# A change to a kernel

A Trainium2 kernel in Tile. Each change is traced through the code before it is run; then its result is given, and at the end why.

## The inputs

From the reference program:

~~~python
D_MODEL = 1024
BATCH = 1
SEQ = 512
DEPTH = 4
N_META = 16
N_MIXERS = 3
N_A = (DEPTH + 2) // 3
N_B = (DEPTH + 1) // 3
N_C = DEPTH // 3
DN_ALPHA = (2.0 * DEPTH) ** 0.25
DN_BETA = (8.0 * DEPTH) ** -0.25
LN_EPS = 1e-5
RMS_EPS = 1e-6
MLA_HEADS = 16
MLA_NOPE = 128
MLA_ROPE = 64
MLA_V = 128
MLA_Q_RANK = 256
MLA_KV_RANK = 128
MLA_IN = MLA_Q_RANK + MLA_KV_RANK + MLA_ROPE
ROPE_BASE = 10000.0
Q_BLOCK = 128
RW_HEAD = 64
RW_HEADS = D_MODEL // RW_HEAD
RW_DECAY_LORA = 64
RW_A_LORA = 64
RW_GATE_LORA = 160
RW_GN_EPS = 64e-5
LRU_WIDTH = 1280
LRU_BLOCKS = 5
LRU_BLOCK = LRU_WIDTH // LRU_BLOCKS
LRU_C = 8.0
LRU_CONV = 4
LRU_CONV_LEFT = 2
D_FF = 2816
FFN_CONV = 3
FFN_CONV_LEFT = 1
kernel_name = 'hybrid_mla_rwkv7_rglru_encoder'
~~~

The reference program's inputs, by name, type and shape:

~~~text
x: float32 [1, 512, 1024]
positions: int32 [1, 512]
meta_tokens: float32 [16, 1024]
ln_g: float32 [4, 2, 1024]
ln_b: float32 [4, 2, 1024]
ffn_w_in: float32 [4, 1024, 5632]
ffn_conv_w: float32 [4, 3, 2816]
ffn_conv_b: float32 [4, 2816]
ffn_w_out: float32 [4, 2816, 1024]
mla_w_in: float32 [2, 1024, 448]
mla_q_norm: float32 [2, 256]
mla_w_q_up: float32 [2, 256, 3072]
mla_kv_norm: float32 [2, 128]
mla_w_kv_up: float32 [2, 128, 16, 256]
mla_w_o: float32 [2, 2048, 1024]
rw_mu: float32 [1, 6, 1024]
rw_w_rkv: float32 [1, 3, 1024, 1024]
rw_w0: float32 [1, 2, 1024]
rw_w1: float32 [1, 2, 1024, 64]
rw_w2: float32 [1, 2, 64, 1024]
rw_a0: float32 [1, 2, 1024]
rw_a1: float32 [1, 2, 1024, 64]
rw_a2: float32 [1, 2, 64, 1024]
rw_g1: float32 [1, 1024, 160]
rw_g2: float32 [1, 160, 1024]
rw_k_k: float32 [1, 1024]
rw_k_a: float32 [1, 1024]
rw_r_k: float32 [1, 1024]
rw_gn_g: float32 [1, 1024]
rw_gn_b: float32 [1, 1024]
rw_w_o: float32 [1, 1024, 1024]
lru_w_in: float32 [1, 1024, 2560]
lru_conv_w: float32 [1, 4, 1280]
lru_conv_b: float32 [1, 1280]
lru_gate_w: float32 [1, 2, 2, 5, 256, 256]
lru_gate_b: float32 [1, 2, 2, 1280]
lru_lambda: float32 [1, 2, 1280]
lru_w_o: float32 [1, 1280, 1024]
~~~

## The kernel

This version passes the check below. Parts that the changes do not touch are left out, as marked.

~~~python
from contextlib import ExitStack
import numpy as np
import concourse.bass as bass
import concourse.tile as tile
from concourse import mybir
F32 = mybir.dt.float32
F32R = mybir.dt.float32r
I32 = mybir.dt.int32
AF = mybir.ActivationFunctionType
ALU = mybir.AluOpType
PSUM = bass.MemoryType.PSUM
DRAM = bass.MemoryType.DRAM
D = 1024
SEQ = 512
META = 16
T = META + SEQ
HT = T // 2
CT = HT // 3
KD = D // 128
DEPTH = 4
ALPHA = (2.0 * DEPTH) ** 0.25
LN_EPS = 1e-5
D_FF = 2816
KF = D_FF // 128
GN_EPS = 64e-5
DECAY = float(np.exp(-0.5) / 2)
NW = SEQ // 64
LRU = 1280
KL = LRU // 128
HEADS = 16
Q_RANK = 256
KV_RANK = 128
ROPE = 64
RMS_EPS = 1e-6
SCALE = (128 + ROPE) ** -0.5
RING = 17 * 128
GRP = 256
MAGIC = 12582912.0
TWO_PI = 2.0 * np.pi
PI_1 = 6.28125
PI_2 = float(np.float32(np.round((TWO_PI - PI_1) * 2.0 ** 22) / 2.0 ** 22))
DEBUG = False
WARM = 0.85
GAP = 100.0
DEEP = 3
BURST = 1
NEED = 4300
FILL = 9000
TICK = 3413.0
SLACK = 0.0
LATENCY = dict(pe=dict(dve=196, act=197, pool=224), dve=dict(dve=127, act=128, pe=205, pool=155, dma=120),
               act=dict(act=150, dve=135, pe=216, pool=170, dma=120), pool=dict(pool=102, dve=74, act=100, pe=203, dma=70),
               dma=dict(pe=1000, dve=950, act=950, pool=983, dma=950))
SLACK_MLA = 20.0
AHEAD_MLA = dict(q=4.0, r=6.0, s=-1.0, v=2.0, o=-2.0, w=-4.0)
AHEAD = {'c': 0.0, 'b': 0.5, 'inv': 0.5, 'r1': -1.5, 'tb': 5, 'at': 3, 'a': 3, 'values': -0.5, 'pair': 1.5, 'bonus': -1, 'post': 3}
PI_3 = float(np.float32(TWO_PI - PI_1 - PI_2))
class Params:
    def __init__(self):
        self.at = {}
        self.n = 0
    def add(self, name, size):
        self.at[name] = (self.n, size // 128)
        self.n += size // 128
# ... lines 65 to 115 left out
        self.after = 650 + 4 * out.shape[0] * n / 360 if eng == "dma" else 0.0
class Eng:
    def __init__(self, key, engine):
        self.key, self.engine = key, engine
    def __getattr__(self, name):
        fn = getattr(self.engine, name)
        return lambda *args, **kw: Op(self.key, fn, name, args, kw)
class Streams:
    def __init__(self, nc, slack):
        self.slack = slack
        self.pe, self.dve, self.act = Eng("pe", nc.tensor), Eng("dve", nc.vector), Eng("act", nc.scalar)
        self.pool, self.dma = Eng("pool", nc.gpsimd), Eng("dma", nc.sync)
        self.free, self.seen, self.alias, self.slots, self.ends = {}, {}, {}, {}, set()
        self.warm, self.work, self.past, self.alone = None, 0.0, [(0.0, 0.0)], None
        self.count, self.streams, self.of = {}, [], {}
    def take(self, kind):
        return ("take", kind)
    def give(self, t):
        return ("give", t)
    def wait(self, *names):
        return ("wait", names)
    def spawn(self, name, gen, prio=0.0):
        return ("spawn", name, gen, prio)
    def only(self, on):
        return ("alone", on)
    def mark(self, name):
        return ("mark", name)
    def add(self, name, gen, prio=0.0):
        self.streams.append([name, gen, prio, next(gen, None)])
    def named(self, t, tag, bufs):
        n = self.count[tag] = self.count.get(tag, -1) + 1
        self.alias[t.tensor.name] = (tag, n % bufs)
        return t
    def later(self, ap, end):
        self.seen[self.region(ap)[0]] = [(0, 128, 0, 1 << 30, end, True, "dve")]
    def taken(self, kind, t):
        self.of[id(t)] = (kind, lambda: t, t)
    def slot(self, kind, make):
        self.slots.setdefault(kind, []).append(make)
    def region(self, ap):
        key = self.alias.get(ap.tensor.name, ap.tensor.name)
        if str(ap.space).endswith(bass.MemoryType.DRAM):
            return key, 0, 1, ap.offset, ap.offset + sum(s * (n - 1) for s, n in ap.ap) + 1
        (ps, pn), free = ap.ap[0], ap.ap[1:]
        p0, f0 = divmod(ap.offset, ps)
        lo = f0 + sum(min(0, s * (n - 1)) for s, n in free)
        hi = f0 + sum(max(0, s * (n - 1)) for s, n in free)
        return key, p0, p0 + pn, lo, hi + 1
    def ready(self, op):
        t = 0.0
        for aps, write in ((op.outs, True), (op.ins, False)):
            for ap in aps:
                key, p0, p1, lo, hi = self.region(ap)
                for q0, q1, a, b, end, w, eng in self.seen.get(key, ()):
                    if (write or w) and q0 < p1 and p0 < q1 and a < hi and lo < b:
                        t = max(t, end + LATENCY[eng].get(op.eng, 0.0))
        return t
# ... lines 173 to 179 left out
        for aps, write in ((op.ins, False), (op.outs, True)):
# ... lines 181 to 216 left out
    def send(self, s, value):
        try:
            s[3] = s[1].send(value)
        except StopIteration:
            s[3] = None
    def did(self, end, work):
        self.past.append((end, work))
        self.work += work
        while self.past[0][0] < end - TICK:
            self.work -= self.past.pop(0)[1]
    def fill(self, start):
        t = self.free.get("pe", 0.0)
        self.did(t, 0.0)
        while self.work < NEED if start - t < GAP else self.work < FILL:
            n = max(64, min(512, int(max((start - t) * 2.4 * WARM, NEED - self.work))) // 2 * 2)
            self.warm(n)
            t += n / 2.4
            self.did(t, n)
        self.free["pe"] = t
# ... lines 236 to 263 left out
class Kern:
    def __init__(self, ctx, tc, a):
# ... lines 266 to 268 left out
        pool = lambda name, bufs, **k: ctx.enter_context(tc.tile_pool(reuse_waits="tile", name=name, bufs=bufs, **k))
# ... lines 270 to 273 left out
        self.par = self.const.tile([128, self.pl.n], F32, name="par")
        nc.sync.dma_start(self.par, a["par"])
        self.ident = self.const.tile([128, 128], F32, name="ident")
        nc.sync.dma_start(self.ident, a["ident"])
        self.ones = self.const.tile([128, 2], F32, name="ones")
        nc.vector.memset(self.ones, 1.0)
        self.h = self.act.tile([128, KD, T], F32, name="h")
    def psum(self, es, mm, sm):
        self.mm = es.enter_context(self.tc.tile_pool(reuse_waits="tile", name="mm", bufs=mm, space=PSUM))
        self.sm = es.enter_context(self.tc.tile_pool(reuse_waits="tile", name="sm", bufs=sm, space=PSUM))
        self.psum2 = lambda: self.mm.tile([128, 2, 512], F32, name="mm", tag="mm")
        self.st = lambda: self.sm.tile([128, 512], F32, name="st", tag="st")
    def open_x(self):
        self.xs = ExitStack()
        xp = self.xs.enter_context(self.tc.tile_pool(reuse_waits="tile", name="xp", bufs=1))
        self.xhi = xp.tile([128, KD, T], F32R, name="xhi")
        self.xlo = xp.tile([128, KD, T], F32R, name="xlo")
    def open_w(self):
        self.ws = ExitStack()
        self.wp = self.ws.enter_context(self.tc.tile_pool(reuse_waits="tile", name="wp", bufs=4))
    def close(self):
        self.ws.close()
        self.xs.close()
    def finish(self, out):
        self.banks()
        self.late_stats()
        self.late_apply()
        self.banks(False)
        for m in range(KD):
            for t0, t1 in ((META, HT), (HT, T)):
                self.nc.sync.dma_start(out[:, m, t0 - META:t1 - META], self.h[:, m, t0:t1])
    def p(self, name, i=0):
        o, n = self.pl.at[name]
        return self.par[:, o + i:o + i + 1]
    def weights(self, src, cols, split=1):
        return self.weights_raw(src, cols, split)[1:]
    def twos(self, src, k0, n):
        got = {}
        def pieces(m):
            g = m // 2
            if g not in got:
                got[g] = self.weights(src[2 * g:2 * g + 2].rearrange("m p c -> p m c"), 2 * n * 128, 2)
            return [([w[:, (m % 2) * n * 128:(m % 2 + 1) * n * 128] for w in got[g]], k0, n)]
        return pieces
    def banks(self, on=True):
        if on and not self.bank:
            self.es_banks = ExitStack()
            pool = self.es_banks.enter_context(self.tc.tile_pool(reuse_waits="tile", name="banks", bufs=8, space=PSUM))
            self.bank = self.st = lambda: pool.tile([128, 512], F32, name="bank", tag="bank")
        elif not on and self.bank:
            self.es_banks.close()
            self.bank = None
    def weights_raw(self, src, cols, split=1):
        nc = self.nc
        raw = self.wp.tile([128, 1024], F32, name="wraw", tag="wraw", bufs=3)
        hi = self.wp.tile([128, 1024], F32R, name="whi", tag="whi")
        lo = self.wp.tile([128, 1024], F32R, name="wlo", tag="wlo")
        nc.sync.dma_start(raw[:, :cols].rearrange("p (m c) -> p m c", m=split) if split > 1 else raw[:, :cols], src)
        nc.scalar.copy(hi[:, :cols], raw[:, :cols])
        nc.vector.tensor_tensor(out=lo[:, :cols], in0=raw[:, :cols], in1=hi[:, :cols].bitcast(F32), op=ALU.subtract)
        return raw, hi, lo
    def split(self, hi, lo, src):
        nc = self.nc
        nc.scalar.copy(hi, src)
        nc.vector.tensor_tensor(out=lo, in0=src, in1=hi.bitcast(F32), op=ALU.subtract)
    def mm3(self, out, w, ws, x, xs, start, stop):
        nc = self.nc
        nc.tensor.matmul(out, lhsT=w[0][ws], rhs=x[0][xs], start=start, stop=False)
        nc.tensor.matmul(out, lhsT=w[0][ws], rhs=x[1][xs], start=False, stop=False)
        nc.tensor.matmul(out, lhsT=w[1][ws], rhs=x[0][xs], start=False, stop=stop)
    def lin(self, ps, pieces, x, halves):
        first, last = pieces[0][1], pieces[-1][1] + pieces[-1][2] - 1
        for w, k0, n in pieces:
            for j in range(n):
                k = k0 + j
                for half in halves:
                    s = slice(half * HT, (half + 1) * HT)
                    self.mm3(self.half(ps, half), w, (slice(None), slice(j * 128, (j + 1) * 128)),
                             *((x(k), (slice(None), s)) if callable(x) else (x, (slice(None), k, s))), k == first, k == last)
    def half(self, ps, half):
        return ps[half][:, :HT] if isinstance(ps, list) else ps[:, half, :HT]
    def two(self, ap):
        return ap.rearrange("p (h t) -> p h t", h=2)
    def rsqrt(self, v, shape):
        nc = self.nc
        y = self.tiny.tile(shape, F32, name="rs_y", tag="rs_y")
        t = self.tiny.tile(shape, F32, name="rs_t", tag="rs_t")
        nc.vector.tensor_scalar(out=y.bitcast(I32), in0=v.bitcast(I32), scalar1=-0.5, scalar2=1597463007.0,
                                op0=ALU.mult, op1=ALU.add)
        for _ in range(3):
            nc.vector.tensor_tensor(out=t, in0=y, in1=y, op=ALU.mult)
            nc.vector.scalar_tensor_tensor(out=t, in0=t, scalar=-0.5, in1=v, op0=ALU.mult, op1=ALU.mult)
            nc.vector.scalar_tensor_tensor(out=y, in0=t, scalar=1.5, in1=y, op0=ALU.add, op1=ALU.mult)
        return y
    def residual_out(self, ln, pieces_of, x, alpha=ALPHA, split=True, whole=0, room=None):
        nc = self.nc
        self.late = ExitStack()
        lp = self.late.enter_context(self.tc.tile_pool(reuse_waits="tile", name="late", bufs=1, side="right"))
        acc, ws, es = [None, lp.tile([128, 2, HT], F32, name="acc1")], {}, ExitStack()
        if room is None:
            tp = es.enter_context(self.tc.tile_pool(reuse_waits="tile", name="tmp", bufs=1))
            room = lambda tag, shape: tp.tile(shape, F32, name=tag, tag=tag, bufs=2)
# ... lines 376 to 394 left out
        for half in range(2):
# ... lines 396 to 404 left out
    def partial_out(self, pieces_of, x, alpha):
        for m in range(KD):
            self.partial(m, pieces_of(m), x, alpha)
    def partial(self, m, pieces, x, alpha):
        ps = [self.bank(), self.bank()]
        for half in range(2):
            self.lin(ps, pieces, x, [half])
            zt = self.h[:, m, half * HT:half * HT + HT]
            self.nc.vector.scalar_tensor_tensor(out=zt, in0=zt, scalar=alpha, in1=self.half(ps, half), op0=ALU.mult, op1=ALU.add)
    def late_stats(self):
        if self.pending:
            self.late_r = self.ln_stats(self.pending[1])
    def late_apply(self):
        if self.pending:
            self.ln_apply(self.pending[0], 1, self.ln_rows(self.late_r), self.pending[2])
            self.late.close()
            self.pending = None
    def ln_stats(self, acc):
        nc = self.nc
        st = self.st()
# ... lines 425 to 428 left out
        m2 = self.tiny.tile([CT, 3, 2], F32, name="m2", tag="m2")
        nc.vector.tensor_scalar(out=m2, in0=st[:CT, 0:6].rearrange("p (c q) -> p c q", q=2), scalar1=1.0 / D,
                                scalar2=None, op0=ALU.mult)
        v = self.tiny.tile([CT, 3], F32, name="v", tag="v")
# ... lines 433 to 435 left out
    def ln_rows(self, stats):
        m2, r = stats
        out = self.st(), self.st()
        for o, x in zip(out, (m2[:, :, 0:1], r.unsqueeze(2))):
            for c in range(3):
                self.nc.tensor.matmul(o[:, c * CT:(c + 1) * CT], lhsT=x[:, c].to_broadcast([CT, 128]),
                                      rhs=self.ident[:CT, :CT], start=True, stop=True)
        return out
# ... lines 444 to 446 left out
        bc, bc2 = rows
# ... lines 448 to 460 left out
    def products(self, src, n, pool):
        nc = self.nc
        tl = lambda name, dt, bufs, pool=self.wp: pool.tile([128, 1024], dt, name=name, tag=name, bufs=bufs)[:, :2 * n].rearrange("p (j c) -> p j c", j=2)
        src = src.rearrange("p (i j c) -> p i j c", i=2, j=2)
        def pair(x, cut=slice(0, 2)):
            hi, lo = tl("whi", F32R, 4), tl("wlo", F32R, 4)
            nc.scalar.copy(hi[:, cut], x[:, cut])
            nc.vector.tensor_tensor(out=lo[:, cut], in0=x[:, cut], in1=hi[:, cut].bitcast(F32), op=ALU.subtract)
            return [(hi[:, j], lo[:, j]) for j in range(2)[cut]]
# ... lines 470 to 482 left out
    def ffn(self, l, split=True):
        nc, a = self.nc, self.a
        with ExitStack() as es:
            self.banks()
            fp = es.enter_context(self.tc.tile_pool(reuse_waits="tile", name=f"ffn{l}", bufs=1))
# ... lines 488 to 490 left out
            ts = [fp.tile([128, 3, K2, HT], F32R, name=n) for n in ("thi", "tlo")]
            pairs = {1: [q[:, 0, 0] for q in xq], 2: [q[:, 1, 0] for q in xq], 3: [q[:, 1, 1] for q in xq],
                     5: [q[:, 0, 1] for q in xq], 6: [t[:, 0] for t in ts], 7: [t[:, 1] for t in ts], 4: [t[:, 2] for t in ts]}
            tmp = [fp.tile([128, K2, HT], F32, name=f"t{i}", tag=n, bufs=6) for i, n in enumerate(("phi", "plo") * 2)]
            def operand_sums():
                for e, e2, p, out, in0, in1 in SUMS:
                    for c in (slice(0, 2), slice(2, 4)):
                        e.tensor_tensor(out=out[:, c], in0=in0[:, c], in1=in1[:, c], op=ALU.subtract)
                        nc.scalar.copy(pairs[p][0][:, c], out[:, c])
                        e2.tensor_tensor(out=pairs[p][1][:, c], in0=out[:, c], in1=pairs[p][0][:, c].bitcast(F32), op=ALU.subtract)
            v, g = nc.vector, nc.gpsimd
            SUMS = ((g, v, 5, tmp[0], h[:, 0, 1], h[:, 0, 0]), (v, g, 6, tmp[1], h[:, 1, 1], tmp[0]),
                    (g, v, 7, tmp[2], h[:, 0, 1], h[:, 1, 1]), (v, g, 4, tmp[3], h[:, 1, 0], tmp[1]))
            live = {}
            def begin(key):
                if key not in live:
                    L = live[key] = dict(gen=self.products(a["ffn_in"][l, key[0] * 2 + key[1]], 512, fp))
                    L["w"] = next(L["gen"])
                    L["t"] = [fp.tile([128, T + 2], F32, name="gp", tag="gp", bufs=4) for _ in range(2)]
                    L["c"] = [[t[:, 1 + j * HT:1 + j * HT + HT] for j in range(2)] for t in L["t"]]
                    L["u"] = [fp.tile([128, HT], F32, name="pu", tag="pu", bufs=3) for _ in range(2)]
                return live[key]
            def product(key, p):
                L = begin(key)
# ... lines 515 to 537 left out
            first = [[fp.tile([128, T + 2], F32, name="gp", tag="gp", bufs=4) for j in range(2)] for kind in range(2)]
# ... lines 539 to 549 left out
            def pieces(m, ch):
                c, n = ch[0], ch[1] - ch[0]
                return [(self.weights(a["ffn_out"][l, m, :, 2 * c * 128:2 * ch[1] * 128], n * 256), 0, 2 * n)]
            def operand(ch, k):
                return [t[:, k % 2] for t in slots[ch[0] + k // 2]]
            ends = [3, 6, 9, 11]
            for i in range(KF // 2):
                cs = []
                for kind in (0, 1):
# ... lines 559 to 565 left out
                    for j in range(2):
                        f = 2 * i + j
                        if kind == 0:
# ... lines 569 to 571 left out
                            c = fp.tile([128, T], F32, name="cv", tag="cv", bufs=2)
# ... lines 573 to 579 left out
                        else:
                            c = cs[j]
                            nc.vector.tensor_tensor(out=c, in0=c, in1=dst[j][:, 1:T + 1], op=ALU.mult)
                            if j == 0:
                                slots.append([fp.tile([128, 2, T], F32R, name=n, tag=n, bufs=6) for n in ("phi", "plo")])
# ... lines 585 to 594 left out
            room = lambda name, shape: fp.tile(shape, F32, name=name, **(dict(tag="pu", bufs=3) if name == "sq" else dict(tag="gp", bufs=4)))
            self.residual_out((l, 1), self.twos(a["ffn_out"][l, :, :, c * 128:], 0, KF - c), lambda k: operand(ch, k), alpha=1.0, split=split, room=room)
    def rope_tables(self):
        nc, a = self.nc, self.a
        self.cos = self.const.tile([128, T], F32, name="cos")
        self.sin = self.const.tile([128, T], F32, name="sin")
        with self.tc.tile_pool(reuse_waits="tile", name="rope", bufs=1) as rp:
            col = rp.tile([128, 2], F32, name="rcol")
            nc.sync.dma_start(col, a["rope_cols"])
            pi = rp.tile([128, SEQ], I32, name="pi")
            nc.sync.dma_start(pi, a["pos"].to_broadcast([128, SEQ]))
            ang = rp.tile([128, T], F32, name="ang")
# ... lines 607 to 610 left out
            for out, turn, shift in ((self.sin, 0.0, 0.0), (self.cos, 0.25, np.pi / 2)):
                k = rp.tile([128, T], F32, name="k", tag="k")
                r = rp.tile([128, T], F32, name="r", tag="r")
# ... lines 614 to 624 left out
    def rotate(self, pool, ps):
        nc = self.nc
        u = pool.tile([128, T], F32, name="ru", tag="ru")
        w = pool.tile([128, T], F32, name="rw", tag="rw")
        for b in range(4):
            o = b ^ 1
            nc.scalar.copy(self.two(w[32 * b:32 * b + 32]), ps[32 * o:32 * o + 32, :, :HT])
        nc.vector.tensor_tensor(out=self.two(u), in0=self.two(self.cos), in1=ps[:, :, :HT], op=ALU.mult)
        nc.vector.tensor_tensor(out=w, in0=w, in1=self.sin, op=ALU.mult)
        return u, w
    def mla(self, l, j):
        nc, a = self.nc, self.a
        x = (self.xhi, self.xlo)
        with ExitStack() as es:
            self.banks()
            mp = es.enter_context(self.tc.tile_pool(reuse_waits="tile", name=f"mla{j}", bufs=1))
            w = [self.weights(a["mla_in"][j, m], 1024) for m in range(3)]
            t = [mp.tile([128, T], F32, name=f"c{m}", tag=tag) for m, tag in enumerate(("qnhi", "qnlo", "ckvn"))]
            sq = [mp.tile([128, T], F32, name=f"csq{m}", tag="p", bufs=4) for m in range(3)]
# ... lines 644 to 660 left out
            v = self.tiny.tile([CT, 2, 6], F32, name="v2", tag="v2")
# ... lines 662 to 670 left out
    def mla_attention(self, es, mp, l, j, t, r, w3):
        nc, a, tc, h = self.nc, self.a, self.tc, self.h
        sch = Streams(nc, SLACK_MLA)
        pe, ve, ac, po, dq = sch.pe, sch.dve, sch.act, sch.pool, sch.dma
        take, give, wait, spawn, mark = sch.take, sch.give, sch.wait, sch.spawn, sch.mark
        pp = es.enter_context(tc.tile_pool(reuse_waits="tile", name=f"mlap{j}", bufs=1, space=PSUM))
        def tl(shape, name, dt=F32, tag=None, bufs=1):
            return mp.tile(shape, dt, name=name, tag=tag or name, bufs=bufs)
        def bank(name, n):
            return sch.named(pp.tile([128, n, 512], F32, name=name, tag=name), name, 1)
# ... lines 681 to 683 left out
        def slots(kind, items):
            for x in items:
                sch.slot(kind, lambda x=x: x)
        slots("w", [(self.wp.tile([128, 1024], F32, name="wraw", tag="wraw", bufs=3), self.wp.tile([128, 1024], F32R, name="whi", tag="whi"),
                     self.wp.tile([128, 1024], F32R, name="wlo", tag="wlo")) for _ in range(2)])
# ... lines 689 to 702 left out
        H = [slice(half * HT, (half + 1) * HT) for half in range(2)]
        A = slice(None)
        def prio(kind, g):
            return AHEAD_MLA[kind] - g
        def spans(c0, n):
            o = 0
            while o < n:
                r = (c0 + o) % RING
                k = min(n - o, RING - r)
                yield o, r, k
                o += k
        def split(hi, lo, src):
            yield ac.copy(hi, src)
            yield ve.tensor_tensor(out=lo, in0=src, in1=hi.bitcast(F32), op=ALU.subtract)
        def scaled(hi, lo, src):
            yield ac.activation(out=hi, in_=src, func=AF.Copy, scale=SCALE)
            yield ve.scalar_tensor_tensor(out=lo, in0=src, scalar=SCALE, in1=hi.bitcast(F32), op0=ALU.mult, op1=ALU.subtract)
        def load(w, src, cols):
            yield dq.dma_start(w[0][:, :cols], src)
            yield from split(w[1][:, :cols], w[2][:, :cols], w[0][:, :cols])
        def mm3(o, w, ws, x, xs, start, stop):
            for i, (p, q) in enumerate(((0, 0), (0, 1), (1, 0))):
                yield pe.matmul(o, lhsT=w[p][ws], rhs=x[q][xs], start=start and i == 0, stop=stop and i == 2)
# ... lines 726 to 738 left out
        def turn(ps, s):
            for b in range(4):
                yield ac.copy(wv[32 * b:32 * b + 32, s], ps[32 * (b ^ 1):32 * (b ^ 1) + 32, 0, :HT])
            yield ve.tensor_tensor(out=u[:, s], in0=self.cos[:, s], in1=ps[:, 0, :HT], op=ALU.mult)
# ... lines 743 to 837 left out
        def values(g):
# ... lines 839 to 850 left out
            for i in range(2):
                yield pe.transpose(pr[:META, 0, 128 * i:128 * i + 128], p[i][0][:, SEQ:], self.ident)
                yield give(p[i])
            yield ac.copy(z[0:META], pr[:META, 0, :GRP])
# ... lines 855 to 879 left out
        def head_out(hd):
# ... lines 881 to 888 left out
            for s in H:
                ps = yield take("pj")
                yield from mm3(ps[:, 0, :HT], uvs[hp][1:], (A, slice(128 * e, 128 * e + 128)), olat[hd], (A, s), True, True)
                yield from split(self.xhi[:, hd % 8, s], self.xlo[:, hd % 8, s], ps[:, 0, :HT])
                yield give(ps)
# ... lines 894 to 898 left out
        def out(q):
            if q:
                yield wait(f"wo{q - 1}")
            for m in range(KD):
                w = yield take("w")
                yield from load(w, a["mla_o"][j, m, q // 2][:, 512 * (q % 2):512 * (q % 2) + 512], 512)
                for s in H:
                    ps = yield take("pj")
                    for k in range(4):
                        yield from mm3(ps[:, 0, :HT], w[1:], (A, slice(128 * k, 128 * k + 128)), (self.xhi, self.xlo),
                                       (A, 4 * (q % 2) + k, s), k == 0, k == 3)
                    yield ve.scalar_tensor_tensor(out=h[:, m, s], in0=h[:, m, s], scalar=1.0 if q else ALPHA, in1=ps[:, 0, :HT],
# ... lines 911 to 925 left out
    def rglru(self, l):
# ... lines 927 to 929 left out
        with ExitStack() as es, ExitStack() as e1:
            self.psum(e1, 3, 2)
            lp = es.enter_context(self.tc.tile_pool(reuse_waits="tile", name="lru", bufs=1))
            def big(name, bufs=1):
                return lp.tile([128, T], F32, name=name, tag=name, bufs=bufs)
# ... lines 935 to 937 left out
            e, s, s2, q = (lp.tile([128, n], F32, name=f"sp{i}") for i in range(4))
            sp = lp.tile([128, 2, n], F32, name="sp")
# ... lines 940 to 955 left out
            gb = lp.tile([128, 4 * KL], F32, name="gb")
            nc.vector.tensor_scalar(out=gb, in0=self.par[:, ob:ob + 4 * KL], scalar1=0.5, scalar2=None, op0=ALU.mult)
            yhi = lp.tile([128, KL, T], F32R, name="yhi")
            ylo = lp.tile([128, KL, T], F32R, name="ylo")
            head = [(0, 0), (0, 1), (1, 0)]
            got = {}
            def proj(key, halves=(0, 1)):
                if key not in got:
                    got[key] = (self.psum2(), self.weights(a["lru_in"][key[0], key[1]], 1024))
                ps, w = got[key]
                self.lin(ps, [(w, 0, KD)], x, halves)
                return ps
# ... lines 968 to 972 left out
            for b in range(KL // 2):
                u, us = [], [lp.tile([128, 2, T], F32R, name=nm, tag=nm, bufs=2) for nm in ("uhi", "ulo")]
                for i in range(2):
                    t = 2 * b + i
                    ps = got.pop((0, t))[0] if (0, t) in head else proj((0, t))
                    up = lp.tile([128, T + 3], F32, name="up", tag="up", bufs=2)
# ... lines 979 to 990 left out
                for i in range(2):
# ... lines 992 to 1001 left out
                    gel.append(g)
                hs = {}
                for d in range(2):
                    w = self.weights(a["lru_gate"][b, d], 1024)
                    for i in range(2):
                        t = 2 * b + i
                        th = []
                        for g in range(2):
                            ps = self.psum2()
                            for half in range(2):
                                for k in range(2):
                                    o = ((g * 2 + i) * 2 + k) * 128
                                    self.mm3(ps[:, half, :HT], w, (slice(None), slice(o, o + 128)), us,
                                             (slice(None), k, slice(half * HT, (half + 1) * HT)), k == 0, k == 1)
                            v = big(f"th{g}", 2)
                            z = gb[:, (2 * d + g) * KL + t:(2 * d + g) * KL + t + 1]
# ... lines 1018 to 1031 left out
                        hd = big(f"h{i}{d}", 1)
                        sl = slice(None, None, -1) if d else slice(None)
                        nc.vector.tensor_tensor_scan(out=hd[:, sl], data0=ex[:, sl], data1=ig[:, sl], initial=0.0,
                                                     op0=ALU.mult, op1=ALU.add)
                        hs[i, d] = hd
                        if d:
                            h0 = hs[i, 0]
                            nc.vector.tensor_tensor(out=h0, in0=h0, in1=hd, op=ALU.add)
                            nc.vector.scalar_tensor_tensor(out=h0, in0=h0, scalar=0.25, in1=gel[i], op0=ALU.mult, op1=ALU.mult)
# ... lines 1041 to 1044 left out
            room = lambda name, shape: lp.tile(shape, F32, name=name, tag="tau" if name == "sq" else "ex", bufs=2)
            self.residual_out((l, 0), self.twos(a["lru_out"][:, :, 768:], 6, 4), (yhi, ylo), alpha=1.0, room=room)
    def rwkv(self, l):
# ... lines 1048 to 1051 left out
        with ExitStack() as es, ExitStack() as e4:
            keep = e4.enter_context(self.tc.tile_pool(reuse_waits="tile", name="rwk", bufs=1, side="right"))
            dram = es.enter_context(self.tc.tile_pool(name="rwd", bufs=1, space=DRAM))
            rkv = dram.tile([3, KD, 128, T], F32, name="rkv")
            saved = dram.tile([128, KD, T], F32, name="saved")
# ... lines 1057 to 1073 left out
    def rwkv_in(self, es, keep, rkv):
        nc, a, h = self.nc, self.a, self.h
        rp = es.enter_context(self.tc.tile_pool(reuse_waits="tile", name="rwi", bufs=1))
        s = rp.tile([128, KD, T], F32, name="sx")
        xf = rp.tile([128, KD, T], F32, name="xf")
        def mix(out, i, m):
            nc.vector.scalar_tensor_tensor(out=out, in0=s[:, m], scalar=self.p(f"rw_mu{i}", m), in1=h[:, m],
                                           op0=ALU.mult, op1=ALU.add)
        hid = {}
        for name, i, n in (("w", 1, 128), ("a", 4, 128), ("g", 5, 160)):
            w = rp.tile([128, KD * 160], F32, name="w1", tag="w1", bufs=2)
# ... lines 1085 to 1099 left out
            for q in range(len(ps)):
                c = min(128, n - 128 * q)
                t = rp.tile([128, T], F32, name="hidf", tag="hidf", bufs=2)[:c]
# ... lines 1103 to 1108 left out
                if name != "g":
                    for d in range(2):
                        z = keep.tile([128, T], F32R, name=f"hid_{name}{d}")
                        o = slice(64 * d, 64 * d + 64)
                        nc.scalar.copy(z[o], t[o])
                        nc.vector.tensor_tensor(out=z[64 - 64 * d:128 - 64 * d], in0=t[o], in1=z[o].bitcast(F32), op=ALU.subtract)
# ... lines 1115 to 1117 left out
                if q == 0:
                    hid["g"] = [keep.tile([128, T], F32R, name=f"hid_g{e}") for e in range(2)]
                    self.split(hid["g"][0], hid["g"][1], t)
                else:
                    z = keep.tile([96, T], F32R, name="hid_gr")
# ... lines 1123 to 1126 left out
        other = [rp.tile([128, KD, T], F32R, name=n) for n in ("yhi", "ylo")]
        for n, i in ((0, 0), (1, 2), (2, 3)):
            x = other if n == 1 else (self.xhi, self.xlo)
            for m in range(KD):
                t = rp.tile([128, T], F32, name="xt", tag="xt", bufs=2)
                mix(t, i, m)
                self.split(x[0][:, m], x[1][:, m], t)
            for m in range(KD):
                ps, w = [self.bank(), self.bank()], self.weights(a["rw_rkv"][n, m], 1024)
                self.lin(ps, [(w, 0, KD)], x, (0, 1))
                o = rp.tile([128, T], F32, name="ro", tag="ro", bufs=2)
# ... lines 1138 to 1141 left out
    def rwkv_scan(self, es, hid, rkv, yall):
        nc, a, tc = self.nc, self.a, self.tc
        sch = Streams(nc, SLACK)
        pe, ve, ac, po, dq = sch.pe, sch.dve, sch.act, sch.pool, sch.dma
        take, give, wait, spawn, mark, only = sch.take, sch.give, sch.wait, sch.spawn, sch.mark, sch.only
        cp = es.enter_context(tc.tile_pool(reuse_waits="tile", name="rwc", bufs=1))
        dp = es.enter_context(tc.tile_pool(name="rwdd", bufs=2, space=DRAM))
        pp = es.enter_context(tc.tile_pool(reuse_waits="tile", name="rwp", bufs=1, space=PSUM))
        def tl(shape, name, bufs=1, dt=F32):
            return sch.named(cp.tile(shape, dt, name=name, tag=name, bufs=bufs), name, bufs)
        def bank(name):
            return sch.named(pp.tile([128, 512], F32, name=name, tag=name), name, 1)
# ... lines 1154 to 1157 left out
        idle, dense = pp.tile([128, 512], F32, name="idle"), hid["w", 0]
        cst = cp.tile([128, a["rw_const"].shape[1]], F32, name="rwcst")
        nc.sync.dma_start(cst, a["rw_const"])
        mask = [cst[:, 128 * d:128 * d + 128] for d in range(2)]
        mask8 = [cst[:, 256 + 64 * d:320 + 64 * d] for d in range(2)]
        blk = cst[:, 384:448].rearrange("p (q t) -> p q t", t=16)
        offb = cst[:, 448:512]
        heads = cst[:, 512:640]
        center = cst[:, 640:768]
        id16 = cst[:66, 768:1024]
        reset = cp.tile([128, T + 1], F32, name="reset")
        nc.vector.memset(reset, 1.0)
        nc.vector.memset(reset[:, 0:T:64], 0.0)
        nc.vector.memset(reset[:, T:T + 1], 0.0)
        bk = cp.tile([128, NW, 2, 128], F32, name="bk")
        bk8 = cp.tile([128, 2, 64], F32, name="bk8")
        xt8 = [cp.tile([64, 32], F32, name=f"xt8{j}") for j in range(2)]
        uv8 = [cp.tile([128, 2, 64], F32, name=f"uv8{j}") for j in range(2)]
        am8s = [cp.tile([128, 2, 64], F32, name=f"am8{j}") for j in range(DEEP)]
# ... lines 1177 to 1179 left out
        half_b = cp.tile([128, 4 * KD], F32, name="half_b")
        nc.vector.tensor_scalar(out=half_b, in0=self.par[:, ob:ob + 4 * KD], scalar1=0.5, scalar2=None, op0=ALU.mult)
        oa = self.pl.at["rw_k_a"][0]
        ka = cp.tile([128, 2, KD], F32, name="ka2")
        nc.vector.tensor_scalar(out=ka[:, 0], in0=self.par[:, oa:oa + KD], scalar1=0.5, scalar2=None, op0=ALU.mult)
        nc.vector.tensor_scalar(out=ka[:, 1], in0=self.par[:, oa:oa + KD], scalar1=-0.5, scalar2=1.0, op0=ALU.mult, op1=ALU.add)
        H = [slice(half * HT, (half + 1) * HT) for half in range(2)]
        E = [slice(64 * e, 64 * e + 64) for e in range(2)]
        E8 = [slice(32 * e, 32 * e + 32) for e in range(2)]
        w64 = lambda t: t[:, 0:SEQ].rearrange("p (w t) -> p w t", t=64)
        win = lambda ps: ps.rearrange("p (w t) -> p w t", t=64)
        def prio(kind, i):
            return AHEAD[kind] - i
        def split(hi, lo, src):
            yield ac.copy(hi, src)
            yield ve.tensor_tensor(out=lo, in0=src, in1=hi.bitcast(F32), op=ALU.subtract)
        def rsqrt(v, y):
            t = tl([CT, 6, 2], "rs_t", 2)
            yield ve.tensor_scalar(out=y.bitcast(I32), in0=v.bitcast(I32), scalar1=-0.5, scalar2=1597463007.0,
                                   op0=ALU.mult, op1=ALU.add)
            for _ in range(3):
                yield ve.tensor_tensor(out=t, in0=y, in1=y, op=ALU.mult)
                yield ve.scalar_tensor_tensor(out=t, in0=t, scalar=-0.5, in1=v, op0=ALU.mult, op1=ALU.mult)
                yield ve.scalar_tensor_tensor(out=y, in0=t, scalar=1.5, in1=y, op0=ALU.add, op1=ALU.mult)
        def over_norm(x, src, prep, after=None):
            st = yield take("ps")
            for c in range(6):
                yield pe.matmul(st[:CT, 2 * c:2 * c + 2], lhsT=src[:, c * CT:(c + 1) * CT], rhs=heads[:, 0:128:64], start=True, stop=True)
            v, r = tl([CT, 6, 2], "hs", 2), tl([CT, 6, 2], "rs_y", 2)
            yield ve.tensor_scalar(out=v, in0=st[:CT, 0:12].rearrange("p (c e) -> p c e", e=2), **prep)
            yield give(st)
            yield from rsqrt(v, r)
            if after:
                yield ve.tensor_scalar(out=r, in0=r, **after)
            for half in range(2):
                bc = yield take("ps")
                for c in range(3):
                    for e in range(2):
                        yield pe.matmul(bc[E[e], c * CT:(c + 1) * CT], lhsT=r[:, 3 * half + c, e:e + 1].to_broadcast([CT, 64]),
                                        rhs=self.ident[:CT, :CT], start=True, stop=True)
                yield ve.tensor_tensor(out=x[:, H[half]], in0=x[:, H[half]], in1=bc[:, :HT], op=ALU.mult)
                yield give(bc)
        def per_window(ps, lhsT, rhs, o=lambda e: E[e]):
            for w in range(NW):
                for e in range(2):
                    r = rhs(w, e)
                    yield pe.matmul(win(ps)[o(e), w, 0:r.shape[-1]], lhsT=lhsT(w, e), rhs=r, start=True, stop=True)
# ... lines 1227 to 1261 left out
        def stage_a(i, hp, d, P, U):
# ... lines 1263 to 1271 left out
            def lora(name, o, out, bias):
                z, o = hid[name, d], o + 128 * d
                for s in H:
                    ps = yield take("ps")
                    yield pe.matmul(ps[:, :HT], lhsT=whi[:, o:o + 128], rhs=z[:, s], start=True, stop=False)
                    yield pe.matmul(ps[:, :HT], lhsT=wlo[own, o:o + 128], rhs=z[own, s], start=False, stop=True)
                    yield ac.activation(out=out[:, s], in_=ps[:, :HT], func=AF.Tanh, scale=0.5, bias=bias)
                    yield give(ps)
            c, ep, en, ta = (tl([128, T], n) for n in ("c", "ep", "en", "ta"))
            yield from lora("w", 0, c, half_b[:, d * KD + hp:d * KD + hp + 1])
            yield ve.tensor_scalar(out=c, in0=c, scalar1=1.0, scalar2=None, op0=ALU.add)
            sl = slice(None, None, -1) if d else slice(None)
            yield ve.tensor_tensor_scan(out=c[:, sl], data0=reset[:, d:T + d][:, sl], data1=c[:, sl], initial=0.0, op0=ALU.mult, op1=ALU.add)
            yield from lora("a", 256, ta, half_b[:, (2 + d) * KD + hp:(2 + d) * KD + hp + 1])
# ... lines 1286 to 1327 left out
            for g in range(2):
                for e in range(2):
# ... lines 1330 to 1333 left out
                    yield ve.tensor_tensor(out=am[:, e, 4 * g:4 * g + 4], in0=pa.rearrange("p (w t) -> p w t", t=128),
                                           in1=mask[d].unsqueeze(1).to_broadcast([128, 4, 128]), op=ALU.mult)
            yield only(False)
            yield give(pas[0])
# ... lines 1338 to 1340 left out
            yield ve.tensor_tensor(out=am8[0:64], in0=pa[0:64, 0:128].rearrange("p (e t) -> p e t", e=2),
                                   in1=mask8[d][0:64].unsqueeze(1).to_broadcast([64, 2, 64]), op=ALU.mult)
            yield give(pa)
            yield spawn(f"inv{i}", inverses(i, d, U), prio("inv", i))
# ... lines 1345 to 1348 left out
        def a_tokens(i, xr, U):
# ... lines 1350 to 1353 left out
            for g in range(2):
                ps = yield take("ps")
                v = ps.rearrange("p (w f) -> p w f", f=128)
                for w in range(4):
                    yield pe.transpose(v[0:64, w], xr[:, 0, (4 * g + w) * 64:(4 * g + w) * 64 + 64], self.ident)
                for e in range(2):
                    yield ac.copy(at[E[e], 4 * g:4 * g + 4], v[0:64, :, E[e]])
                yield give(ps)
            ps = yield take("ps")
            yield pe.transpose(ps[0:32, 0:128], xr[:, 0, SEQ:SEQ + 32], self.ident)
            for e in range(2):
                yield ac.copy(at8[E8[e]], ps[0:32, E[e]])
            yield give(ps)
        def bk_tokens(U):
            tb, tb8 = tl([128, 2, NW, 64], "tb", DEEP), tl([64, 2, 64], "tb8", DEEP)
            U["tb"], U["tb8"] = tb, tb8
            for e in range(2):
                ps = yield take("ps")
                for w in range(NW):
                    yield pe.transpose(ps[:, w * 64:w * 64 + 64], bk[E[e], w, e], self.ident[E[e], E[e]])
                yield ac.copy(tb[:, e], win(ps))
                yield give(ps)
            for e in range(2):
                ps = yield take("ps")
                yield pe.transpose(ps[0:64, 0:64], bk8[E[e], e], self.ident[E[e], E[e]])
                yield ac.copy(tb8[:, e], ps[0:64, 0:64])
                yield give(ps)
# ... lines 1381 to 1394 left out
        def inverses(i, d, U):
            am, am8 = U["am"], U["am8"]
            sc = sch.named(dp.tile([66, 1040], F32, name="sc", tag="sc"), "sc", 2)
# ... lines 1398 to 1408 left out
            for j in range(15):
                t = j if d else 15 - j
                n, m = 15 - j, j + 1
                rs = slice(t + 1, 16) if d else slice(0, t)
                cs = slice(0, t + 1) if d else slice(t, 16)
                yield po.tensor_tensor(out=tmp[:, :n, :m], in0=bu[:, rs, t:t + 1].to_broadcast([66, n, m]),
                                       in1=x[:, t:t + 1, cs].to_broadcast([66, n, m]), op=ALU.mult)
                yield po.tensor_tensor(out=x[:, rs, cs], in0=x[:, rs, cs], in1=tmp[:, :n, :m], op=ALU.add)
            yield ac.copy(dt[:, 1], dt[:, 0].rearrange("p s t -> p t s"))
            yield mark(f"blocks{i}")
            sd = sch.named(dp.tile([130, 256], F32, name="sd", tag="sd"), "sd", 2)
# ... lines 1420 to 1427 left out
        def stage_b(i, hp, d, P, U):
# ... lines 1429 to 1431 left out
            for j in (1, 0):
                yield ve.tensor_tensor(out=dd[j], in0=dc[:, j].unsqueeze(2).to_broadcast([128, NW, 4, 16]),
                                       in1=blk.unsqueeze(1).to_broadcast([128, NW, 4, 16]), op=ALU.mult)
            dtr, dn = (t.rearrange("p w q t -> p w (q t)") for t in dd)
            nn = tl([128, NW, 64], "nn")
            ps = yield take("rb")
            yield from per_window(ps, lambda w, e: am[E[e], e, w, 0:64], lambda w, e: dn[E[e], w])
            yield ve.tensor_tensor(out=nn, in0=win(ps), in1=offb.unsqueeze(1).to_broadcast([128, NW, 64]), op=ALU.mult)
            yield give(ps)
            if i >= 2:
# ... lines 1442 to 1448 left out
            for lo, hi, c0, c1 in ((b0, b0 + 32, 32 - b0, 64 - b0), (b0, 16 + 48 * d, 48 * (1 - d), 64 - 48 * d)):
                n = c1 - c0
                ps = yield take("rb")
                rows = [slice(64 * e + lo, 64 * e + hi) for e in range(2)]
                for w in range(NW):
                    for e in range(2):
# ... lines 1455 to 1475 left out
        def chain(i, hp, d, P, U):
# ... lines 1477 to 1480 left out
            S = None
            order = list(range(NW + 1))
            for w in order[::-1] if d else order:
# ... lines 1484 to 1507 left out
                if more:
                    p1 = pc[:, w:w + 1]
                    if S is not None:
                        sp = tl([128, 64], "sp", 2)
                        yield po.tensor_tensor(out=sp, in0=S, in1=p1.to_broadcast([128, 64]), op=ALU.mult)
                    ps = yield take("ch")
                    for e in range(2):
# ... lines 1515 to 1525 left out
                if more:
# ... lines 1527 to 1532 left out
                    S = s1
# ... lines 1534 to 1544 left out
        def bonus(hp, P):
            yield wait(f"a{2 * hp + 1}")
            t = P["kds"]
            yield po.tensor_tensor(out=t, in0=t, in1=P["r"], op=ALU.mult)
            hr = tl([128, 128], "hr")
            yield ve.tensor_scalar(out=hr, in0=heads, scalar1=self.p("rw_r_k", hp), scalar2=None, op0=ALU.mult)
            for s in H:
                ps = yield take("ps")
                yield pe.matmul(ps[:, :HT], lhsT=hr, rhs=t[:, s], start=True, stop=True)
                yield ve.tensor_tensor(out=t[:, s], in0=P["v"][:, s], in1=ps[:, :HT], op=ALU.mult)
                yield give(ps)
        def post(hp, P):
# ... lines 1557 to 1569 left out
            yield po.tensor_tensor(out=y, in0=y, in1=t, op=ALU.add)
            g, c = hid["g"], slice(0, 128)
            for s in H:
                ps = yield take("ps")
# ... lines 1574 to 1580 left out
        for hp in range(KD):
            P = {}
# ... lines 1583 to 1595 left out
    def split_h(self):
        for m in range(KD):
            self.split(self.xhi[:, m], self.xlo[:, m], self.h[:, m])
def vec(v):
    return np.ascontiguousarray(np.asarray(v).reshape(-1, 128).T)
def pack(w, ms):
    K = w.shape[0]
    return np.ascontiguousarray(np.stack([w[:, m].reshape(K // 128, 128, len(m)).transpose(1, 0, 2).reshape(128, -1) for m in ms]))
def tiles(n):
    return [np.arange(i * 128, (i + 1) * 128) for i in range(n)]
def host(i):
    i = {k: np.asarray(v) for k, v in i.items()}
    pl = param_layout()
    par = np.zeros((128, pl.n), np.float32)
    def put(name, v):
        o, n = pl.at[name]
        par[:, o:o + n] = vec(v)
    out = {}
    for l in range(DEPTH):
# ... lines 1615 to 1619 left out
        put(f"fc_b{l}", i["ffn_conv_b"][l])
    order = [[np.arange(c, c + 128) for c in (k * D_FF + 256 * t, k * D_FF + 256 * t + 128)] for t in range(KF // 2) for k in range(2)]
    out["ffn_in"] = np.stack([np.stack([np.concatenate(list(pack(w, o)), 1) for o in order]) for w in i["ffn_w_in"]])
    out["ffn_out"] = np.stack([pack(i["ffn_w_out"][l], tiles(KD)) for l in range(DEPTH)])
    ins, qs, uvs, os_ = [], [], [], []
    for j in range(2):
        put(f"mla_qn{j}", i["mla_q_norm"][j])
        put(f"mla_kvn{j}", i["mla_kv_norm"][j])
        pe = np.arange(384, 448)
        ins.append(pack(i["mla_w_in"][j], tiles(3) + [np.concatenate([pe, pe])]))
        wq, kv = i["mla_w_q_up"][j], i["mla_w_kv_up"][j]
        cols = [np.arange(h * 192, h * 192 + 128) for h in range(HEADS)]
        nope = pack(wq, cols)
        rope = pack(wq, [np.concatenate([np.arange(h * 192 + 128, h * 192 + 192) for h in (2 * p, 2 * p + 1)]) for p in range(8)])
        uk = kv[:, :, :128].transpose(1, 2, 0)
        qs.append(np.concatenate([nope[0::2], nope[1::2], rope, uk[0::2], uk[1::2]], 2))
# ... lines 1636 to 1647 left out
    for n in "wa":
        out[f"rw_{n}1"] = pack(np.concatenate([i[f"rw_{n}1"][0, 0], i[f"rw_{n}1"][0, 1]], 1), [np.arange(128)])[0]
    out["rw_g1"] = pack(i["rw_g1"][0], [np.arange(160)])[0]
    out["rw_rkv"] = np.stack([pack(i["rw_w_rkv"][0, n], tiles(KD)) for n in range(3)])
    g2 = np.zeros((256, D), np.float32)
# ... lines 1653 to 1656 left out
    out["rw_o"] = pack(i["rw_w_o"][0], tiles(KD))
    p, c = np.arange(128)[:, None], np.arange(128)[None, :]
    cst = [np.where(c < 64, p % 64 < c, p % 64 <= c - 64), np.where(c < 64, p % 64 > c, p % 64 >= c - 64)]
    c = np.arange(64)[None, :]
    cst += [np.where(c < 32, p % 32 < c, p % 32 <= c - 32), np.where(c < 32, p % 32 > c, p % 32 >= c - 32)]
    cst += [c // 16 == (p % 64) // 16, c // 16 != (p % 64) // 16]
    same = np.arange(128)[None, :] // 64 == p // 64
    cst += [same, np.eye(128) - same / 64, np.tile(np.eye(16).reshape(1, 256), (128, 1))]
    out["rw_const"] = np.concatenate(cst, 1).astype(np.float32)
    for k in range(4):
        put(f"lc_w{k}", i["lru_conv_w"][0, k])
    put("lc_b", i["lru_conv_b"][0])
# ... lines 1669 to 1678 left out
    out["meta_pos"] = np.tile(np.arange(META, dtype=np.float32), (128, 1))
    freq = (10000.0 ** (-np.arange(0, ROPE, 2, dtype=np.float64) / ROPE)).astype(np.float32)
    sign = np.repeat(np.array([-1, 1, -1, 1], np.float32), 32)
    out["rope_cols"] = np.ascontiguousarray(np.stack([np.tile(freq, 4), sign], 1))
    x = np.concatenate([i["meta_tokens"], i["x"][0]], 0)
    out["x"] = np.ascontiguousarray(x.T.reshape(KD, 128, T).transpose(1, 0, 2))
    out["ident"] = np.eye(128, dtype=np.float32)
    out["par"] = par
    return out
_NAMES = ["x", "par", "ident", "pos", "meta_pos", "rope_cols", "ffn_in", "ffn_out", "mla_in", "mla_q", "mla_uv", "mla_o",
# ... lines 1689 to 1707 left out
def kernel(**inputs):
# ... lines 1709 to 1713 left out
    for name in _NAMES:
        v = np.ascontiguousarray(arrays[name])
        feed[f"in_{name}_dram"] = v
        a[name] = nc.dram_tensor(f"in_{name}_dram", v.shape, mybir.dt.from_np(v.dtype), kind="ExternalInput").ap()
    out = nc.dram_tensor("out_0_dram", (128, KD, SEQ), F32, kind="ExternalOutput").ap()
# ... lines 1719 to 1724 left out
~~~

## The check

Each version is built for the chip and then run in the instruction-level simulator with its race detector on. The run must end, and the outputs must be finite and agree with the reference within bounds. A version can fail by a data race, a semaphore race, a deadlock, NaN or inf, wrong values, a read of memory that it has not written, or a refusal by the build. The simulator fills memory that was never written with NaN and refuses most reads of bytes that still belong to an earlier tile. Tile gives a tile its slot at its first write; tiles of one tag take their slots in the order in which the code first writes them, while other ready work may be reordered; a deadlock over slots is found when the kernel is built.

## Change 1, to the kernel above

~~~diff
--- before.py
+++ after.py
@@ -16,6 +16,7 @@
 T = META + SEQ
 HT = T // 2
 CT = HT // 3
+QT = T // 4
 KD = D // 128
 DEPTH = 4
 ALPHA = (2.0 * DEPTH) ** 0.25
@@ -1165,6 +1166,8 @@
         heads = cst[:, 512:640]
         center = cst[:, 640:768]
         id16 = cst[:66, 768:1024]
+        sums = cst[:, 1024:1056]
+        spread = cst[:, 1056:1184]
         reset = cp.tile([128, T + 1], F32, name="reset")
         nc.vector.memset(reset, 1.0)
         nc.vector.memset(reset[:, 0:T:64], 0.0)
@@ -1194,7 +1197,7 @@
             yield ac.copy(hi, src)
             yield ve.tensor_tensor(out=lo, in0=src, in1=hi.bitcast(F32), op=ALU.subtract)
         def rsqrt(v, y):
-            t = tl([CT, 6, 2], "rs_t", 2)
+            t = tl([128, QT], "rs_t")
             yield ve.tensor_scalar(out=y.bitcast(I32), in0=v.bitcast(I32), scalar1=-0.5, scalar2=1597463007.0,
                                    op0=ALU.mult, op1=ALU.add)
             for _ in range(3):
@@ -1203,20 +1206,19 @@
                 yield ve.scalar_tensor_tensor(out=y, in0=t, scalar=1.5, in1=y, op0=ALU.add, op1=ALU.mult)
         def over_norm(x, src, prep, after=None):
             st = yield take("ps")
-            for c in range(6):
-                yield pe.matmul(st[:CT, 2 * c:2 * c + 2], lhsT=src[:, c * CT:(c + 1) * CT], rhs=heads[:, 0:128:64], start=True, stop=True)
-            v, r = tl([CT, 6, 2], "hs", 2), tl([CT, 6, 2], "rs_y", 2)
-            yield ve.tensor_scalar(out=v, in0=st[:CT, 0:12].rearrange("p (c e) -> p c e", e=2), **prep)
+            for q in range(4):
+                yield pe.matmul(st[32 * q:32 * q + 32, 0:QT], lhsT=sums, rhs=src[:, q * QT:(q + 1) * QT], start=True, stop=True)
+            v, r = tl([128, QT], "hs"), tl([128, QT], "rs_y")
+            yield ve.tensor_scalar(out=v, in0=st[:, 0:QT], **prep)
             yield give(st)
             yield from rsqrt(v, r)
             if after:
                 yield ve.tensor_scalar(out=r, in0=r, **after)
             for half in range(2):
                 bc = yield take("ps")
-                for c in range(3):
-                    for e in range(2):
-                        yield pe.matmul(bc[E[e], c * CT:(c + 1) * CT], lhsT=r[:, 3 * half + c, e:e + 1].to_broadcast([CT, 64]),
-                                        rhs=self.ident[:CT, :CT], start=True, stop=True)
+                for c in range(2):
+                    q = slice(32 * (2 * half + c), 32 * (2 * half + c) + 32)
+                    yield pe.matmul(bc[:, c * QT:(c + 1) * QT], lhsT=spread[q], rhs=r[q], start=True, stop=True)
                 yield ve.tensor_tensor(out=x[:, H[half]], in0=x[:, H[half]], in1=bc[:, :HT], op=ALU.mult)
                 yield give(bc)
         def per_window(ps, lhsT, rhs, o=lambda e: E[e]):
@@ -1662,6 +1664,8 @@
     cst += [c // 16 == (p % 64) // 16, c // 16 != (p % 64) // 16]
     same = np.arange(128)[None, :] // 64 == p // 64
     cst += [same, np.eye(128) - same / 64, np.tile(np.eye(16).reshape(1, 256), (128, 1))]
+    q = np.arange(32)[None, :]
+    cst += [q == p // 64, np.arange(128)[None, :] // 64 == p % 32]
     out["rw_const"] = np.concatenate(cst, 1).astype(np.float32)
     for k in range(4):
         put(f"lc_w{k}", i["lru_conv_w"][0, k])
~~~

### Trace

1. The hunks, in order.
- Constants: `QT = T // 4` = 528/4 = 132.
- `rwkv_scan`: new views `sums = cst[:, 1024:1056]` and `spread = cst[:, 1056:1184]`.
- `rsqrt`: tag `rs_t` goes from [88, 6, 2] with 2 buffers to [128, 132] with 1.
- `over_norm`, statistics: four matmuls into `st[32q:32q+32, 0:132]` of one "ps" bank; tags `hs` and `rs_y` become [128, 132] with 1 buffer.
- `over_norm`, broadcast: per half, two matmuls with `lhsT=spread[q]`, `rhs=r[q]` into `bc[:, c*132:(c+1)*132]`.
- `host`: two blocks appended to `rw_const`.

2. Constant columns. The old widths are 128+128+64+64+64+64+128+128+256 = 1024, which agrees with `id16 = cst[:66, 768:1024]`. `q == p // 64` has shape [128, 32] and fills 1024:1056. `arange(128) // 64 == p % 32` has shape [128, 128] and fills 1056:1184. The tile is sized by `a["rw_const"].shape[1]` and `nc.sync.dma_start(cst, a["rw_const"])` writes all of it, so both views are written before their first read.

3. Statistics by hand. `sums[p, j]` is 1 where j == p//64, so column 0 picks partitions 0-63, column 1 picks 64-127, and columns 2-31 are zero. Output `st[32q + j, t]` is the sum over head j of `src[:, 132q + t]`.
- q=0: partitions 0:32, tokens 0:132.
- q=2: partitions 64:96, tokens 264:396.
- q=3: partitions 96:128, tokens 396:528.
K is 128, M is 32, N is 132, within 512. All 128 partitions of columns 0:132 are written, so `in0=st[:, 0:QT]` reads nothing unwritten.

4. Can those four writes share a bank? They are column tiles (0, 0), (0, 32), (0, 64), (0, 96) of the same rows. The Trainium skill, "PSUM — Partial Sum Buffer", quotes the vendor that different column tiles may access one bank at the same time on disjoint partitions. Each has `start=True, stop=True` and clears the bits of its own quadrant only. The output start partitions 0/32/64/96 are the permitted tile positions. Closed.

5. Do the 30 zero rows of each quadrant produce inf or NaN? `v` there is `prep` applied to 0; `prep` and `after` come from callers that are left out. Worst case v = 0: the seed is 0·(-0.5) + 1597463007 as bits, y ≈ 1.3e19. Then `t = y*y` ≈ 1.7e38, finite, below 3.4e38. `t*(-0.5)*v` = 0, and y becomes 1.5y ≈ 2.0e19. On the second trip `y*y` ≈ 3.9e38 overflows to inf, inf·0 gives NaN, and `spread` row zero times NaN would spread NaN over `bc`. That holds only if `prep` leaves v at or near zero. With an epsilon or floor such as 64e-5 or 1e-24, y is at most about 1e12 and its square 1e24, finite. The printed lines show `GN_EPS` and a `prep` slot for such a term, but not the calls. This stays open as possible.

6. Broadcast values. `spread[p, m]` is 1 where m//64 == p%32. For quarter Q = 2·half + c, `bc[m, 132c + t]` = Σ over rows j of `spread[32Q + j, m] · r[32Q + j, t]` = `r[32Q + m//64, t]`, the factor of head m//64 for token 132Q + t. For half 1, c=1: column 132 + t of `bc` meets `x[:, 264 + 132 + t]`, token 396 + t = 132·3 + t. The indices match, and columns 0:264 of `bc` are all written before `in1=bc[:, :HT]`.

7. Operand legality of the broadcast. `lhsT=spread[q]` is [32, 128] and `rhs=r[q]` is [32, 132], both SBUF fp32, both starting at partition 32Q. The Trainium skill, "TensorE: Matmul & The Clock Gate", says the row position comes from where the two operands start, at 0/32/64/96. Q = 0..3 gives exactly those four, so the slices are legal by that rule.

8. Neighbours on TensorE in the broadcast. Do two row tiles write one bank?
- half 0: `bc` is one bank. c=0 uses rows 0:32 (row tile 0) and writes `bc[:, 0:132]`; c=1 uses rows 32:64 (row tile 32) and writes `bc[:, 132:264]`.
- half 1: row tiles 64 and 96, again one bank.
Both outputs span all 128 partitions, so all four quadrants of the bank are shared. The old code used `rhs=self.ident[:CT, :CT]` for all six matmuls, every one starting at row 0 with K=88, differing only in column tile by `E[e]`. The new pair differs in row tile.

9. Does anything order the pair? The two matmuls are yielded back to back. They have no data dependency: the columns are disjoint, the inputs are only read, and neither waits on the other. Tile serialises same-bank pairs of two different engines within a tensor, but gives two TensorE instructions queue order only, which does not suffice across row tiles of one tiling mode in one bank × quadrant. Matmuls start and end in program order, yet those in different row groups run at the same time, starting a few nanoseconds apart. The PSUM page states that different row tiles must not access one bank at once, that software has to synchronise them, and that such writes into one bank × quadrant were measured to raise the collision error at four or more fp32 columns; here there are 132. `emit`, `step` and `run` are left out. The printed `ready` only estimates times from overlapping regions, and columns 0:132 and 132:264 do not overlap, so it puts no delay between them. An instruction of another stream falling between them would be no semaphore either. Where the kernel itself changes row tile in print, `bk_tokens` does `take("ps")` anew for each `e`, one bank per row tile, and `per_window` sends each `e` to different partitions; `lora` accumulates on the same region. The new pair has neither separation: an unordered bank conflict.

10. Buffers cut from 2 to 1. `hs`, `rs_y` and `rs_t` now have one slot each. If two `over_norm` streams overlap, the second's write of `v` waits for the release of the first's tile. The first stream's remaining reads of `r` would have to stand earlier in the code order; if the scheduler interleaves the second's write of `rs_y` ahead of them while PSUM banks are held in a cycle, the build finds a deadlock. The callers and their `wait` lines are left out, so this is possible, not shown.

11. Space. New tags take 3 × 528 = 1584 bytes per partition before padding, against 6 × 48 before; `cst` grows by 160 × 4 = 640 bytes. Growth is about 2 KiB, and the pool total cannot be formed from the printed lines.

12. Weighing. A build refusal for space or a slot deadlock would come first but rests on unseen lines. NaN from the zero rows arises only in `rsqrt`, before the broadcast, and needs a `prep` without a floor. The conflict of step 9 follows from printed lines on every call: `lhsT=spread[q], rhs=r[q]` at two row tiles into one `bc` bank with nothing between. The forecast is a PSUM bank conflict reported as a data race at the first `over_norm` broadcast.

Verdict before the run: it fails with a data race (chance of passing: 14 in 100).

### Result

The version failed with a data race.

~~~text
PsumBankConflict: PSUM bank conflict (core 0): PE WRITE(ps1_11421) and the earlier PE WRITE(ps1_11421) both use PSUM bank 2, partitions 0-31, and nothing orders them: the earlier instruction is PE instruction #7140 and engine PE is only synchronized with PE instructions through #7119. PSUM collision: two Tensor Engine matmuls from different row tiles (stationary operands at SBUF partitions 0 and 32, tiling mode 32x128) write the same PSUM bank quadrant (partitions 0-127 and 0-127) without ordering. The PE array runs different row tiles of one tiling mode concurrently; on trn2 this is NRT error 1004 (PSUM_COLLISION) at 4 or more fp32 columns per matmul and silently wrong sums at 1-2 columns.
Prior Instruction I-11436 :  PE Matmult wait:S[Activation_49]>=910 out=[dt.float32@ps1_11421_set:[[512, 128], [1, 132]]] in=[dt.float32@rs_y_11384_set:[[132, 32], [1, 132]], dt.float32@rwcst_11269_set+1056:[[1184, 32], [1, 128]]] start_tensor_calc=True stop_tensor_calc=True tile_size=(32, 128) tile_position=(0, 0) 
Current Instruction I-11437 :  PE Matmult out=[dt.float32@ps1_11421_set+132:[[512, 128], [1, 132]]] in=[dt.float32@rs_y_11384_set+4224:[[132, 32], [1, 132]], dt.float32@rwcst_11269_set+38944:[[1184, 32], [1, 128]]] start_tensor_calc=True stop_tensor_calc=True tile_size=(32, 128) tile_position=(32, 0)  update:S[PE_49]+=16
~~~

## Trying a fix

Step 9 found this. Matmuls I-11436 and I-11437, tile positions (0, 0) and (32, 0), are `c = 0` and `c = 1` writing one `bc`, `ps1_11421` in bank 2. A repair must separate them by bank or by a wait; one `take("ps")` per quarter supplies it.

~~~diff
--- before.py
+++ after.py
@@ -1215,10 +1215,9 @@
             if after:
                 yield ve.tensor_scalar(out=r, in0=r, **after)
-            for half in range(2):
+            for c in range(4):
                 bc = yield take("ps")
-                for c in range(2):
-                    q = slice(32 * (2 * half + c), 32 * (2 * half + c) + 32)
-                    yield pe.matmul(bc[:, c * QT:(c + 1) * QT], lhsT=spread[q], rhs=r[q], start=True, stop=True)
-                yield ve.tensor_tensor(out=x[:, H[half]], in0=x[:, H[half]], in1=bc[:, :HT], op=ALU.mult)
+                q, s = slice(32 * c, 32 * c + 32), slice(c * QT, (c + 1) * QT)
+                yield pe.matmul(bc[:, :QT], lhsT=spread[q], rhs=r[q], start=True, stop=True)
+                yield ve.tensor_tensor(out=x[:, s], in0=x[:, s], in1=bc[:, :QT], op=ALU.mult)
                 yield give(bc)
         def per_window(ps, lhsT, rhs, o=lambda e: E[e]):
~~~

Each quarter's matmul now has its bank to itself. If a bank comes round again, the next matmul waits for the Vector multiply that read the previous one, which orders the row tiles. Four quarters of 132 cover all 528 tokens, and no stream holds more than one bank here. Left over are NaN from the zero rows if a left-out `prep` has no floor, and the single buffers of `hs`, `rs_y` and `rs_t`; both look unlikely. Chance of passing: 83 in 100.

The patched version passed the check.

The run confirms that one `take("ps")` per quarter separates the row tiles, by bank or by a wait; the patched version was not run on a chip. The patch cures the fault and keeps the change's layout, giving up the shared bank and the single multiply per half: four takes and multiplies replace two. Running both matmuls from one row tile would also have removed the fault, so "must separate them by bank or by a wait" is too strict. The printed lines of `over_norm` hold one bank at a time, but whether a caller holds another is left out. The remarks on `prep` and the single buffers rest on left-out callers too.

## Why change 1 failed

The deciding rule comes from the Trainium skill, "PSUM — Partial Sum Buffer": different row tiles of one tiling mode must not write one bank × quadrant at once, and program order does not keep them apart. With 132 fp32 columns a chip would be expected to raise the collision error too. Before the change, all six matmuls of a bank took `self.ident[:CT, :CT]` and their `lhsT` from partition 0, so there was no second row tile.

The trace in hindsight. Steps 8 and 9 decided it, naming the reported pair. Step 9 is wrong to list `lora` among the row-tile changes that stand "in print": `own` is left out, so its rows are not shown. That `lora` "accumulates on the same region" would also be no separation by the PSUM page. Steps 5, 10 and 11 rested on left-out lines, as did step 9's remark on `emit`, `step` and `run`. The failing run reached the simulator, so the build found no space or slot fault. The patched version keeps the zero rows, contracts over them, and keeps one buffer for `hs`, `rs_y` and `rs_t`; its passing run showed neither NaN nor a deadlock.

To carry over. When a change slices `lhsT` and `rhs` at different start partitions for neighbouring matmuls, check whether their outputs share a PSUM bank and quadrant; disjoint columns and queue order do not separate row tiles of one tiling mode.
